# A change to a kernel

A Trainium2 kernel in raw Bass. Each change is traced through the code before it is run; then its result is given, and at the end why.

## The inputs

From the reference program:

~~~python
D_MODEL = 1024
BATCH = 1
SEQ = 2048
DEPTH = 1
DEC_BATCH = 1
DEC_SEQ = 64
PAST_LEN = 512
CHUNK = 64
EPS = 1e-6
GLA_HEADS = 4
GLA_DK = 64
GLA_DV = 128
GLA_KW = GLA_HEADS * GLA_DK
GLA_VW = GLA_HEADS * GLA_DV
GLA_RANK = 16
GLA_TAU = 16.0
POOL_WINDOWS = (2, 4, 8, 16)
POOL_GROUPS = 4
POOL_GW = 128
POOL_W = POOL_GROUPS * POOL_GW
POOL_BUF = 15
GDN_HEADS = 4
GDN_DK = 128
GDN_DV = 128
GDN_KW = GDN_HEADS * GDN_DK
GDN_VW = GDN_HEADS * GDN_DV
CONV_W = 4
GDN_CONV_CH = 2 * GDN_KW + GDN_VW
N_BRANCH = 3
SPLIT_SIZES = (GLA_KW, GLA_KW, GLA_VW, GLA_RANK, GLA_VW,
               POOL_W, POOL_W,
               GDN_CONV_CH, GDN_HEADS, GDN_HEADS, GDN_VW,
               N_BRANCH * D_MODEL)
D_IN = sum(SPLIT_SIZES)
kernel_name = 'hybrid_gla_pool_gdn_stream_step'
_drawn_inputs = setup_inputs
def setup_inputs(seed: int = 0) -> dict:
    key = jax.random.key(seed)
    ks = jax.random.split(key, 24)
    f32 = jnp.float32
    def nrm(k, shape, scale):
        return jax.random.normal(k, shape, f32) * scale
    dt = jnp.exp(jax.random.uniform(ks[21], (DEPTH, GDN_HEADS), f32, math.log(1e-3), math.log(1e-1)))
    return {
        'x_prompt': nrm(ks[0], (BATCH, SEQ, D_MODEL), 1.0),
        'x_sample': nrm(ks[1], (DEC_BATCH, DEC_SEQ, D_MODEL), 1.0),
        'state_gla': nrm(ks[2], (DEPTH, DEC_BATCH, GLA_HEADS, GLA_DK, GLA_DV), 0.3),
        'state_gdn': nrm(ks[3], (DEPTH, DEC_BATCH, GDN_HEADS, GDN_DK, GDN_DV), 0.1),
        'cache_gdn_conv': nrm(ks[4], (DEPTH, DEC_BATCH, CONV_W - 1, GDN_CONV_CH), 1.0),
        'cache_pool': nrm(ks[5], (DEPTH, DEC_BATCH, POOL_BUF, POOL_W), 1.0),
        'norm_pre': 1.0 + nrm(ks[6], (DEPTH, D_MODEL), 0.05),
        'w_in': nrm(ks[7], (DEPTH, D_MODEL, D_IN), D_MODEL ** -0.5),
        'gla_wf2': nrm(ks[8], (DEPTH, GLA_RANK, GLA_KW), GLA_RANK ** -0.5),
        'gla_bf': nrm(ks[9], (DEPTH, GLA_KW), 0.1),
        'gla_norm': 1.0 + nrm(ks[10], (DEPTH, GLA_VW), 0.05),
        'gla_wo': nrm(ks[11], (DEPTH, GLA_VW, D_MODEL), GLA_VW ** -0.5),
        'pool_w': nrm(ks[12], (DEPTH, POOL_GROUPS, POOL_GW, POOL_GW), POOL_GW ** -0.5),
        'pool_scale': 1.0 + nrm(ks[13], (DEPTH, POOL_W), 0.1),
        'pool_wo': nrm(ks[14], (DEPTH, POOL_W, D_MODEL), POOL_W ** -0.5),
        'gdn_conv': nrm(ks[15], (DEPTH, CONV_W, GDN_CONV_CH), CONV_W ** -0.5),
        'gdn_a_log': jnp.log(jax.random.uniform(ks[16], (DEPTH, GDN_HEADS), f32, 1.0, 16.0)),
        'gdn_dt_bias': dt + jnp.log(-jnp.expm1(-dt)),
        'gdn_norm': 1.0 + nrm(ks[17], (DEPTH, GDN_VW), 0.05),
        'gdn_wo': nrm(ks[18], (DEPTH, GDN_VW, D_MODEL), GDN_VW ** -0.5),
        'w_out': nrm(ks[19], (DEPTH, D_MODEL, D_MODEL), D_MODEL ** -0.5),
        'norm_post': 1.0 + nrm(ks[20], (DEPTH, D_MODEL), 0.05),
    }
def setup_inputs(seed=0):
    import zlib
    import numpy as np
    out = dict(_drawn_inputs(seed))
    spreads = {}
    factors = {}
    for name, (base, spread) in spreads.items():
        noise = np.random.default_rng([zlib.crc32(name.encode()), seed]).standard_normal(out[name].shape)
        drawn = base * np.exp(spread * noise) if base else spread * noise
        out[name] = jnp.asarray(drawn.astype(out[name].dtype))
    for name, factor in factors.items():
        out[name] = (out[name] * factor).astype(out[name].dtype)
    return out
~~~

## The kernel

This version passes the check below. Parts that the changes do not touch are left out, as marked.

~~~python
from contextlib import ExitStack
import concourse.bass as bass
from concourse import mybir
F32 = mybir.dt.float32
F32R = mybir.dt.float32r
ALU = mybir.AluOpType
ACT = mybir.ActivationFunctionType
P = 128
DM = 1024
KD = DM // P
NP_ = 2048
NS_ = 64
NT = NP_ + NS_
TILES = 6
TW = NT // TILES
HEADS = 4
CHUNKS = NP_ // P
EPS = 1e-6
LEVELS = 7
ROW = 2144
POOL_HALO = 15
CONV_HALO = 3
C_IDENT = 0
# ... lines 24 to 26 left out
M_UPPER = 0
# ... lines 28 to 35 stand in the diff
F_POOL = F_SILU + 8
# ... lines 37 to 42 stand in the diff
A_CONV = A_POOL + 4
A_GATE = A_CONV + 12
R_GLA_Q, R_GLA_K, R_GLA_V = 0, 2, 4
R_LOGF = 8
# ... lines 47 to 53 left out
AT_F, AT_G, AT_B = 0, 32, 64
# ... lines 55 to 58 left out
class Held:
    def __init__(self, nc):
        self.nc, self.semaphores = nc, []
    def add(self, semaphore):
        self.semaphores.append(semaphore)
        return semaphore
    def __enter__(self):
        return self
# ... lines 67 to 72 stand in the diff
    tiles = CHUNKS + 1
    with ExitStack() as ctx, Held(nc) as held:
        def sb(name, shape, dt=F32):
            return ctx.enter_context(nc.sbuf_tensor(name, shape, dt))
        def sem(name):
            return held.add(nc.alloc_semaphore(name))
# ... lines 79 to 82 left out
        sums = sb("sums", [P, 2])
# ... lines 84 to 87 left out
        ident = consts[:, C_IDENT:C_IDENT + P]
# ... lines 89 to 98 left out
        with nc.Block() as block:
# ... lines 100 to 113 left out
            def _(act):
# ... lines 115 to 123 left out
                                         scale=-0.5).then_inc(rstd_ready, 1)
# ... lines 125 to 130 stand in the diff
                    statistics(i * 2 + 1, i, 1)
# ... lines 132 to 164 left out
            def _(pe):
# ... lines 166 to 173 left out
                with pe.Fori(1, CHUNKS // 2) as i:
                    for u in range(2):
                        pe.wait_ge(lo_ready, i * 2 + (u - 1))
# ... lines 177 to 183 stand in the diff
        def sem(name):
            return held.add(nc.alloc_semaphore(name))
# ... lines 186 to 188 left out
        X = sb("row_x", [P, 2, ROW])
        Y = sb("row_y", [P, 2, ROW])
        T = sb("row_t", [P, ROW])
# ... lines 192 to 208 left out
        dense_ready = sem("dense_ready")
        act_free = sem("act_free")
# ... lines 211 to 237 left out
        gate_stored = [sem("gate_stored0"), sem("gate_stored1")]
        feat, gates, outs = d["feat"], d["gates"], d["branch_out"]
        PARAMS = 12 * 16
        with nc.Block() as block:
            @block.gpsimd
            def _(pool):
                def split(i, f, p):
                    pool.wait_ge(w_landed[p], i * 16 + 16)
                    raw = w_raw[:, p].rearrange("p (k m) -> p k m", k=KD)
                    nc.gpsimd.tensor_tensor(w_hi[:, p], raw, zeros, ALU.add).then_inc(w_high, 1)
                    pool.wait_ge(w_high, f + 1)
                    nc.gpsimd.tensor_tensor(w_lo[:, p], raw, w_hi[:, p].bitcast(F32),
                                            ALU.subtract).then_inc(w_split, 1)
                nc.gpsimd.memset(zero[:, :], 0.0).then_inc(zero_set, 1)
# ... lines 252 to 263 stand in the diff
                    pe.wait_ge(w_split, f + 1)
# ... lines 265 to 328 left out
                    square_sums(i * 2 + 2)
# ... lines 330 to 336 stand in the diff
            def _(act):
                def tiles(f, write):
# ... lines 339 to 344 stand in the diff
                def special(t, tile):
                    mm = nc.scalar.copy(X[:, 0, t * TW:(t + 1) * TW], tile)
                    mm.then_inc(act_free, 1)
# ... lines 348 to 420 left out
                def norm_exp(j, q_scale):
# ... lines 422 to 425 left out
                    else:
                        nc.scalar.activation(T[:, 0:NT], T[:, 0:NT], ACT.Exp,
                                             scale=-0.5).then_inc(norm_ready, 1)
# ... lines 429 to 434 stand in the diff
                    for t in range(TILES):
                        act.wait_ge(dense_ready, j * TILES + (F_CONV * TILES + t + 1))
# ... lines 437 to 456 left out
# ... lines 457 to 464 stand in the diff
                act.wait_ge(qkv_stored[1], 6 * 16)
# ... lines 466 to 472 stand in the diff
            @block.vector
            def _(dve):
# ... lines 475 to 627 left out
                conv_silu(9, 0, last=True)
                conv(10, 1, 5 * 16)
# ... lines 630 to 635 stand in the diff
                    sp.dma_start(w_raw[:, p], d["w_in"][bass.ds(f, 1)].rearrange("a p n -> p (a n)")) \
# ... lines 637 to 693 left out
                store(feat[:, R_GDN_V + 3], Y[:, 0, 0:NT], qkv_ready, 12, qkv_stored[0])
                sp.dma_start(d["new_pool_prompt"], pool_out[:, 0]).then_inc(caches_stored, 16)
# ... lines 696 to 714 stand in the diff
            return ctx.enter_context(nc.sbuf_tensor(name, shape, dt))
# ... lines 716 to 721 stand in the diff
# ... lines 722 to 728 left out
        M = sb("M", [P, HEADS, P])
        M0 = sb("M0", [P, HEADS, P])
        X = sb("X", [P, HEADS, P])
        XT = sb("XT", [P, HEADS, P])
        XTb = sb("XTb", [P, HEADS, P])
        Z = sb("Z", [P, HEADS, P])
# ... lines 735 to 740 left out
        U = sb("U", [P, HEADS, P])
        state = sb("state", [P, HEADS, P])
        b_sum = sb("b_sum", [P, 2, P])
# ... lines 744 to 750 stand in the diff
        gla_state = sb("gla_state", [P, HEADS, P])
# ... lines 752 to 776 stand in the diff
        z_ready = held.add(nc.alloc_semaphore("z_ready"))
        z_taken = held.add(nc.alloc_semaphore("z_taken"))
        x_products = held.add(nc.alloc_semaphore("x_products"))
# ... lines 780 to 785 stand in the diff
        state_landed = held.add(nc.alloc_semaphore("state_landed"))
        state_stored = held.add(nc.alloc_semaphore("state_stored"))
# ... lines 788 to 794 stand in the diff
# ... lines 795 to 800 left out
        def half_of(h):
            return slice(64 * (h % 2), 64 * (h % 2) + 64)
        def levels_of(n):
            return n.bit_length() - 1
        with nc.Block() as block:
            @block.sync
# ... lines 807 to 812 stand in the diff
                    now(sp, "out_ready", c)
# ... lines 814 to 829 stand in the diff
                sp.dma_start(d["new_gdn_prompt"].rearrange("h d v -> d h v"), state[:, :, :]).then_inc(state_stored, 16)
                for h in range(HEADS):
                    sp.dma_start(d["new_gla_prompt"][h], gla_state[half_of(h), h]).then_inc(state_stored, 16)
# ... lines 833 to 840 left out
                for h in range(HEADS):
                    sp.dma_start(d["new_gla_sample"][h], gla_state[half_of(h), h]).then_inc(state_stored, 16)
# ... lines 843 to 848 stand in the diff
# ... lines 849 to 851 left out
            def _(pe):
                matmul, transpose = nc.tensor.matmul, nc.tensor.transpose
# ... lines 854 to 859 stand in the diff
# ... lines 860 to 862 left out
                    mm.then_inc(S["vt"], 1)
                    before(pe, "dSg_taken", c)
# ... lines 865 to 873 stand in the diff
                                    upper[0:n, 0:n], start=True, stop=True)
                    mm.then_inc(S["grow"], 1)
# ... lines 876 to 881 left out
                    for h in range(HEADS):
# ... lines 883 to 901 stand in the diff
                    mm.then_inc(S["R"], 1)
                    def pairs(h):
                        rows = half_of(h)
                        b = h // 2
                        if h == 0:
                            now(pe, "KF_ready", c)
                            now(pe, "QF_ready", c)
# ... lines 909 to 949 stand in the diff
                    for h in range(HEADS):
                        matmul(ring[1][:, h, 0:n], gla_v[0:n, h], gla_att[0:n, h, 0:n], start=True, stop=False)
# ... lines 952 to 955 left out
                    now(pe, "XTb_ready", c)
# ... lines 957 to 962 stand in the diff
# ... lines 963 to 970 left out
                    mm.then_inc(S["dS"], 1)
# ... lines 972 to 980 stand in the diff
# ... lines 981 to 983 left out
            def _(act):
                copy, activation = nc.scalar.copy, nc.scalar.activation
                def head_norm(c, n, which, ready, taken, done):
                    s = sq[which][:, :, 0:n]
                    now(act, ready, c)
                    activation(s, ring[which][:, :, 0:n], ACT.Ln, bias=eps[:, 0:1], scale=1.0 / P) \
# ... lines 990 to 995 stand in the diff
                    before(act, "R_taken", c)
                    copy(v_tok[0:n], ring[1][0:n]).then_inc(S["vt_taken"], 1)
                    now(act, "grow", c)
                    before(act, "dec_args", c)
                    copy(g_row[:, :, 0:n], ring[0][:, :, 0:n]).then_inc(S["grow_taken"], 1)
                    now(act, "grow_taken", c)
# ... lines 1002 to 1007 stand in the diff
# ... lines 1008 to 1015 left out
# ... lines 1016 to 1021 stand in the diff
                    before(act, "outg_ready", c)
# ... lines 1023 to 1035 stand in the diff
                tt = nc.gpsimd.tensor_tensor
                def chunk(c, i, p, n):
                    I = inputs[:, p]
                    def over_heads(x):
                        return x.rearrange("p (a b) -> p a b", a=1).to_broadcast([n, HEADS, n])
# ... lines 1041 to 1064 left out
                    for b in range(2):
                        last = tt(QF[:, :, b, 0:n], q[:, :, b].to_broadcast([P, LEVELS + 1, n]),
                                  F[:, 0:LEVELS + 1, b, 0:n], ALU.mult)
# ... lines 1068 to 1073 stand in the diff
                    tt(out_sb[0][:, :, 0:n], oz[0][:, :, 0:n], sq[0][:, :, 0:n], ALU.mult).then_inc(S["out_ready"], 1)
# ... lines 1075 to 1080 left out
            def _(dve):
                tt, stt, cp = nc.vector.tensor_tensor, nc.vector.scalar_tensor_tensor, nc.vector.tensor_copy
                def chunk(c, i, p, n):
                    I = inputs[:, p]
                    L = levels_of(n)
                    def over_heads(x, m=HEADS):
                        return x.rearrange("p (a b) -> p a b", a=1).to_broadcast([n, m, n])
# ... lines 1088 to 1140 left out
                    now(dve, "vt_taken", c)
# ... lines 1142 to 1167 stand in the diff
                        now(dve, name + "_squared", c)
# ... lines 1169 to 1208 left out
def branch_phase(nc, d):
    K = 12
    TT = 256
    TILES_B = NP_ // TT
    with ExitStack() as ctx, Held(nc) as held:
        def sb(name, shape, dt=F32):
            return ctx.enter_context(nc.sbuf_tensor(name, shape, dt))
        def sem(name):
            return held.add(nc.alloc_semaphore(name))
# ... lines 1218 to 1223 left out
        gate = sb("gate", [P, 2, 12, TT])
# ... lines 1225 to 1228 left out
        wo_landed = [sem("wo_landed0"), sem("wo_landed1")]
# ... lines 1230 to 1235 stand in the diff
        outs, gates = d["branch_out"], d["gates"]
# ... lines 1237 to 1239 left out
        with nc.Block() as block:
# ... lines 1241 to 1278 left out
            def _(act):
                def tile(t, i, p, n):
                    act.wait_ge(o_landed, t * 16 + 16)
# ... lines 1282 to 1287 stand in the diff
                def tile(t, i, p, n):
# ... lines 1289 to 1305 left out
            def _(dve):
                def low(t, p, n):
                    dve.wait_ge(o_high, t + 1)
                    nc.vector.tensor_tensor(o_lo[:, p, :, 0:n], o_raw[:, :, 0:n],
                                            o_hi[:, p, :, 0:n].bitcast(F32), ALU.subtract).then_inc(o_split, 1)
# ... lines 1311 to 1317 stand in the diff
                    nc.vector.tensor_tensor(prod[:, m % 2, :, 0:n], y[:, m % 2, 0:3, 0:n], g,
                                            ALU.mult).then_inc(y_gated, 1)
# ... lines 1320 to 1352 left out
def output_phase(nc, d):
    with ExitStack() as ctx, Held(nc) as held:
        def sb(name, shape, dt=F32):
            return ctx.enter_context(nc.sbuf_tensor(name, shape, dt))
        def sem(name):
            return held.add(nc.alloc_semaphore(name))
# ... lines 1359 to 1386 left out
        with nc.Block() as block:
# ... lines 1388 to 1418 left out
            def _(act):
# ... lines 1420 to 1424 left out
                def statistics(t, p, n):
# ... lines 1426 to 1433 left out
# ... lines 1434 to 1439 stand in the diff
# ... lines 1440 to 1495 left out
            def _(pool):
                def tile(t, i, p, n):
# ... lines 1498 to 1501 left out
                    nc.gpsimd.tensor_tensor(result[0:n, p], normed[0:n, p], x_in[0:n, p],
                                            ALU.add).then_inc(result_ready, 1)
                per_tile(pool, tile)
# ... lines 1505 to 1516 stand in the diff
    import numpy as np
# ... lines 1518 to 1520 left out
    row, col = i[:, None], i[None, :]
    c[:, C_IDENT:C_IDENT + P] = np.eye(P)
    c[:, C_ONES:C_ONES + P] = 1
    c[:, C_CNT:C_CNT + 16] = 1.0 / (1 + np.arange(16))
# ... lines 1525 to 1536 stand in the diff
    x = {k: np.asarray(v) for k, v in x.items()}
# ... lines 1538 to 1607 left out
~~~

## The check

Each version is built for the chip and then run in the instruction-level simulator with its race detector on. The run must end, and the outputs must be finite and agree with the reference within bounds. A version can fail by a data race, a semaphore race, a deadlock, NaN or inf, wrong values, a read of memory that it has not written, or a refusal by the build. The simulator fills memory that was never written with NaN and refuses most reads of bytes that still belong to an earlier tile.

## Change 1, to the kernel above

~~~diff
--- before.py
+++ after.py
@@ -28,8 +28,9 @@
 M_NEG = M_UPPER + P
 M_POS = M_NEG + P
 M_LOW = M_POS + P
-M_LOWT = M_LOW + LEVELS * P
-M_END = M_LOWT + (LEVELS + 1) * P
+M_PAIRS = M_LOW + P
+HALF = P // 2
+M_END = M_PAIRS + LEVELS * HALF
 F_SPECIAL = 0
 F_COPY = 1
 F_SILU = F_COPY + 8
@@ -37,6 +38,9 @@
 F_CONV = F_POOL + 8
 F_GATE = F_CONV + 12
 F_END = F_GATE + 24
+LATE_GATES = CHUNKS
+EARLY_GATES = 24 - LATE_GATES
+F_LATE = F_GATE + EARLY_GATES
 A_SPECIAL = 0
 A_COPY = 1
 A_POOL = A_COPY + 8
@@ -67,6 +71,14 @@
     def __exit__(self, *error):
         self.nc.clear_and_free_semaphores(self.semaphores)
         self.nc.all_engine_barrier()
+def use_log_exp_tables(nc):
+    nc.scalar.preload_act_table_set("natural_log_exp_and_others")
+def second_halves(x, s):
+    return x.rearrange("p h (m t) -> p h m t", t=2 * s)[:, :, :, s:2 * s]
+def first_halves(x, s):
+    return x.rearrange("p h (m t) -> p h m t", t=2 * s)[:, :, :, 0:s]
+def halves_packed(x, s):
+    return x.rearrange("p h (m t) -> p h m t", t=s)
 def column(tensor, n):
     return tensor[:, n:n + 1] if isinstance(n, int) else tensor[:, bass.ds(n, 1)]
 def norm_phase(nc, d, hi, lo, consts):
@@ -125,6 +137,7 @@
                 def high(t, u, n=P):
                     act.wait_ge(turned_ready, t + 1)
                     nc.scalar.copy(hi[:, :, bass.ds(t * P, n)], turned[:, u, :, 0:n]).then_inc(hi_ready, 1)
+                use_log_exp_tables(nc)
                 act.wait_ge(eps_set, 1)
                 statistics(0, 0, 0)
                 with act.Fori(0, CHUNKS // 2) as i:
@@ -177,7 +190,7 @@
                         turn(i * 2 + u, u)
                 pe.wait_ge(lo_ready, CHUNKS - 1)
                 turn(CHUNKS, 0)
-def project_phase(nc, d, hi, lo, consts):
+def project_phase(nc, d, hi, lo, h_all, consts):
     with ExitStack() as ctx, Held(nc) as held:
         def sb(name, shape, dt=F32):
             return ctx.enter_context(nc.sbuf_tensor(name, shape, dt))
@@ -252,12 +265,12 @@
                 pool.wait_ge(zero_set, 1)
                 split(0, 0, 0)
                 split(0, 1, 1)
-                with pool.Fori(1, F_END // 2) as i:
+                with pool.Fori(1, F_LATE // 2) as i:
                     for p in range(2):
                         pool.wait_ge(dense_ready, i * (2 * TILES) + (p - 1) * TILES)
                         split(i, i * 2 + p, p)
-                pool.wait_ge(dense_ready, (F_END - 2) * TILES)
-                split(F_END // 2, F_END - 1, 0)
+                pool.wait_ge(dense_ready, (F_LATE - 2) * TILES)
+                split(F_LATE // 2, F_LATE - 1, 0)
             @block.tensor
             def _(pe):
                 def project(f, p, own, before):
@@ -330,7 +343,7 @@
                 conv_project(8, 1)
                 square_sums(7)
                 conv_project(9, 0)
-                with pe.Fori(0, 13) as i:
+                with pe.Fori(0, 1 + EARLY_GATES // 2) as i:
                     conv_project(i * 2 + 10, 1)
                     conv_project(i * 2 + 11, 0)
             @block.scalar
@@ -339,6 +352,7 @@
                     for t in range(TILES):
                         act.wait_ge(dense_ready, f * TILES + (t + 1))
                         write(t, dense[:, t % 2, 0:TW])
+                use_log_exp_tables(nc)
                 act.wait_ge(params_landed, PARAMS)
                 nc.scalar.activation(small[AT_G:AT_G + 4, S_NEGA:S_NEGA + 1],
                                      small[AT_G:AT_G + 4, S_NEGA:S_NEGA + 1], ACT.Exp).then_inc(act_done, 1)
@@ -429,6 +443,7 @@
                 def conv_slot(j, p, normed=None, square=True):
                     write = conv_block(p)
                     if normed is not None:
+                        use_log_exp_tables(nc)
                         for t in range(TILES):
                             norm_logs(j - 2, t)
                     at_least(act, conv_ready, j - 1)
@@ -457,8 +472,7 @@
                 conv_slot(11, 0, square=False)
                 def gate_block(i, f, p):
                     def write(t, tile):
-                        nc.scalar.activation(Y[:, p, t * TW:(t + 1) * TW], tile,
-                                             ACT.Sigmoid).then_inc(act_free, 1)
+                        nc.scalar.copy(Y[:, p, t * TW:(t + 1) * TW], tile).then_inc(act_free, 1)
                     tiles(f, write)
                 act.wait_ge(qkv_ready, 11)
                 conv_sigmoid(11, 0)
@@ -466,7 +480,7 @@
                 gate_block(0, F_GATE, 1)
                 act.wait_ge(qkv_stored[0], 6 * 16)
                 gate_block(0, F_GATE + 1, 0)
-                with act.Fori(1, 12) as i:
+                with act.Fori(1, EARLY_GATES // 2) as i:
                     for p in (1, 0):
                         act.wait_ge(gate_stored[p], i * 16)
                         gate_block(i, i * 2 + (F_GATE + 1 - p), p)
@@ -630,6 +644,11 @@
                 conv_silu(10, 1, last=True)
                 conv(11, 0, 5 * 16)
                 conv_silu(11, 0, last=True)
+                for t in range(TILES):
+                    dve.wait_ge(dense_ready, (F_LATE - 1) * TILES + t + 1)
+                    cols = slice(t * TW, (t + 1) * TW)
+                    nc.vector.tensor_tensor(h_all[:, :, cols], hi[:, :, cols].bitcast(F32),
+                                            lo[:, :, cols].bitcast(F32), ALU.add)
             @block.sync
             def _(sp):
                 def load(i, f, p):
@@ -696,19 +715,19 @@
                 sp.dma_start(d["new_pool_sample"], pool_out[:, 1]).then_inc(caches_stored, 16)
                 sp.dma_start(d["new_conv_prompt"], conv_out[:, 0]).then_inc(caches_stored, 16)
                 sp.dma_start(d["new_conv_sample"], conv_out[:, 1]).then_inc(caches_stored, 16)
-                with sp.Fori(0, 10) as i:
+                with sp.Fori(0, EARLY_GATES // 2 - 2) as i:
                     for p in (1, 0):
                         load_next(i * 2 + (F_GATE + 3 - p), p)
                         sp.wait_ge(act_free, i * (2 * TILES) + (A_GATE + 2 - p) * TILES)
                         sp.dma_start(gates[:, bass.ds(i * 2 + (1 - p), 1)].rearrange("p a n -> p (a n)"),
                                      Y[:, p, 0:NT]).then_inc(gate_stored[p], 16)
-                for n in range(20, 24):
+                for n in range(EARLY_GATES - 4, EARLY_GATES):
                     p = 1 - n % 2
                     store(gates[:, n], Y[:, p, 0:NT], act_free, (A_GATE + n + 1) * TILES, gate_stored[p])
                 sp.wait_ge(caches_stored, 4 * 16)
                 for p in range(2):
-                    sp.wait_ge(gate_stored[p], 12 * 16)
-def chunk_phase(nc, d, consts):
+                    sp.wait_ge(gate_stored[p], EARLY_GATES // 2 * 16)
+def chunk_phase(nc, d, consts, h_all):
     UPDATES = 2 * (LEVELS - 1) - 1
     with ExitStack() as ctx, Held(nc) as held:
         def sb(name, shape, dt=F32):
@@ -716,6 +735,8 @@
         def bank(name, shape=(P, HEADS, P)):
             return ctx.enter_context(nc.psum_tensor(name, list(shape), F32))
         masks = sb("masks", [P, M_END])
+        gate_w = sb("gate_w", [P, 2, KD, P])
+        gate_row = sb("gate_row", [P, 2, TW])
         eps = sb("chunk_eps", [P, 1])
         inputs = sb("inputs", [P, 2, R_END, P])
         decay_beta = sb("decay_beta", [P, 2, HEADS])
@@ -744,7 +765,7 @@
         F = sb("F", [P, LEVELS + 2, 2, P])
         KF = sb("KF", [P, LEVELS + 1, 2, P])
         QF = sb("QF", [P, LEVELS + 1, 2, P])
-        masked = sb("masked", [P, LEVELS + 1, P])
+        masked = sb("masked", [P, HEADS, LEVELS, HALF])
         gla_att = sb("gla_att", [P, HEADS, P])
         gla_v = sb("gla_v", [P, HEADS, P])
         gla_k = sb("gla_k", [P, 2, P])
@@ -752,25 +773,28 @@
         sq = [sb("sq_gdn", [P, HEADS, P]), sb("sq_gla", [P, HEADS, P])]
         oz = [sb("oz_gdn", [P, HEADS, P]), sb("oz_gla", [P, HEADS, P])]
         out_sb = [sb("out_gdn", [P, HEADS, P]), sb("out_gla", [P, HEADS, P])]
-        z_bank = bank("z_bank")
-        xt_bank = bank("xt_bank")
-        x_bank = bank("x_bank")
-        pair_bank = bank("pair_bank", (P, LEVELS + 1, P))
+        z_bank = bank("z_bank", (P, 512))[:, 0:HEADS * HALF].rearrange("p (h t) -> p h t", h=HEADS)
+        both_banks = bank("x_and_xt_bank", (P, 2, HEADS, HALF))
+        xt_bank, x_bank = both_banks[:, 0], both_banks[:, 1]
+        pair_bank = bank("pair_bank", (P, 8, HALF))
+        gate_bank = bank("gate_bank", (P, 2, 512))
         ring = [bank("ring0"), bank("ring1"), bank("ring2")]
         ident = consts[:, C_IDENT:C_IDENT + P]
         ones = consts[:, C_ONES:C_ONES + P]
         upper = masks[:, M_UPPER:M_UPPER + P]
-        ITEMS = ("gbt", "gcol", "vt", "kt", "grow", "KK", "QK", "vtg", "m0t", "R", "kdtg", "Og", "U", "O", "dS",
+        level_masks = masks[:, M_PAIRS:M_END].rearrange("p (l t) -> p l t", t=HALF)
+        ITEMS = ("gbt", "gcol", "vt", "kt", "grow", "KK", "QK", "vtg", "diag_even", "diag", "m0t", "R", "kdtg", "Og", "U", "O", "dS",
                  "dSg", "SSQ", "SSQg")
         PE_ = ITEMS
         DVE_ = ("gb_taken", "gcol_taken", "kt_taken", "KK_taken", "QK_taken", "m0t_taken", "R_taken",
                 "O_scaled", "Og_scaled", "dS_taken", "dSg_taken", "b_ready", "F_diffs", "KF_ready",
-                "XTb_ready", "gla_att_ready", "dcol_diff")
+                "XTb_ready", "dcol_diff",
+                "diag_taken")
         ACT_ = ("vt_taken", "grow_taken", "e_row_ready", "d_col_ready", "dec_qk_ready", "dec_kk_ready",
                 "vtg_taken", "kdtg_taken", "U_taken", "F_abs", "F_ready", "O_squared", "Og_squared", "SSQ_taken",
                 "SSQg_taken", "rs_ready", "rsg_ready")
         POOL_ = ("diff_ready", "dec_args", "M0_ready", "X_ready", "k_dec_ready", "q_dec_ready", "QF_ready",
-                 "out_ready", "outg_ready")
+                 "gla_att_ready", "out_ready", "outg_ready")
         EARLY = {"SSQ_taken", "SSQg_taken", "dSg_taken", "dSg", "dS_taken", "O", "Og", "out_ready", "outg_ready",
                  "R_taken", "dec_args", "KK_taken", "QK_taken", "QF_ready", "q_dec_ready", "kdtg"}
         S = {n: held.add(nc.alloc_semaphore(n)) for n in PE_ + DVE_ + ACT_ + POOL_}
@@ -780,6 +804,11 @@
         x_updated = held.add(nc.alloc_semaphore("x_updated"))
         pairs_ready = held.add(nc.alloc_semaphore("pairs_ready"))
         pairs_masked = held.add(nc.alloc_semaphore("pairs_masked"))
+        att_added = held.add(nc.alloc_semaphore("att_added"))
+        gate_w_landed = [held.add(nc.alloc_semaphore(f"gate_w_landed{p}")) for p in range(2)]
+        gate_ready = held.add(nc.alloc_semaphore("gate_ready"))
+        gate_taken = held.add(nc.alloc_semaphore("gate_taken"))
+        gate_stored = [held.add(nc.alloc_semaphore(f"late_gate_stored{p}")) for p in range(2)]
         in_landed = [held.add(nc.alloc_semaphore(f"in_landed{p}")) for p in range(2)]
         masks_landed = held.add(nc.alloc_semaphore("masks_landed"))
         eps_ready = held.add(nc.alloc_semaphore("eps_ready"))
@@ -788,7 +817,7 @@
         state_zero = held.add(nc.alloc_semaphore("state_zero"))
         out_stored = held.add(nc.alloc_semaphore("out_stored"))
         outg_stored = held.add(nc.alloc_semaphore("outg_stored"))
-        feat, outs = d["feat"], d["branch_out"]
+        feat, outs, gates = d["feat"], d["branch_out"], d["gates"]
         def now(eng, name, c):
             eng.wait_ge(S[name], c + (2 if name in EARLY else 1))
         def before(eng, name, c):
@@ -807,6 +836,16 @@
             def _(sp):
                 def load(c, p, n=P):
                     sp.dma_start(inputs[:, p, :, 0:n], feat[:, :, bass.ds(c * P, n)]).then_inc(in_landed[p], 16)
+                def load_gate_w(block, p):
+                    sp.dma_start(gate_w[:, p].rearrange("p k m -> p (k m)"),
+                                 d["w_in"][bass.ds(block + F_LATE, 1)].rearrange("a p n -> p (a n)")) \
+                        .then_inc(gate_w_landed[p], 16)
+                def store_gates(c):
+                    for t in range(TILES):
+                        sp.wait_ge(gate_taken, c * TILES + (t + 3))
+                        sp.dma_start(gates[:, bass.ds(c + EARLY_GATES, 1), t * TW:(t + 1) * TW]
+                                     .rearrange("p a n -> p (a n)"), gate_row[:, t % 2]) \
+                            .then_inc(gate_stored[t % 2], 16)
                 def store(c, n=P):
                     now(sp, "outg_ready", c)
                     sp.dma_start(outs[:, 0:4, bass.ds(c * P, n)], out_sb[1][:, :, 0:n]).then_inc(outg_stored, 16)
@@ -814,16 +853,24 @@
                     sp.dma_start(outs[:, 8:12, bass.ds(c * P, n)], out_sb[0][:, :, 0:n]).then_inc(out_stored, 16)
                 sp.sem_inc(out_stored, 16)
                 sp.sem_inc(outg_stored, 16)
+                for q in range(2):
+                    sp.sem_inc(gate_stored[q], 16)
                 load(0, 0)
+                load_gate_w(0, 0)
                 sp.dma_start(masks[:, :], d["masks"]).then_inc(masks_landed, 16)
                 load(1, 1)
+                load_gate_w(1, 1)
                 with sp.Fori(0, CHUNKS // 2 - 1) as i:
                     for p in range(2):
                         c = i * 2 + p
+                        store_gates(c)
+                        load_gate_w(i * 2 + (p + 2), p)
                         store(c)
                         load(i * 2 + (p + 2), p)
+                store_gates(CHUNKS - 2)
                 store(CHUNKS - 2)
                 load(CHUNKS, 0, NS_)
+                store_gates(CHUNKS - 1)
                 store(CHUNKS - 1)
                 now(sp, "dS_taken", CHUNKS - 1)
                 now(sp, "dSg_taken", CHUNKS - 1)
@@ -843,6 +890,8 @@
                 sp.wait_ge(state_stored, 10 * 16)
                 sp.wait_ge(out_stored, 16 * (CHUNKS + 2))
                 sp.wait_ge(outg_stored, 16 * (CHUNKS + 2))
+                for q in range(2):
+                    sp.wait_ge(gate_stored[q], 16 * (LATE_GATES * TILES // 2 + 1))
             def per_chunk(eng, chunk):
                 with eng.Fori(0, CHUNKS // 2) as i:
                     chunk(i * 2, i, 0, P)
@@ -854,6 +903,21 @@
                 def chunk(c, i, p, n):
                     I = inputs[:, p]
                     L = levels_of(n)
+                    sample = isinstance(c, int) and c == CHUNKS
+                    steps = [0]
+                    def gate_products(count):
+                        for g in range(steps[0], 0 if sample else steps[0] + count):
+                            t, k = g // KD, g % KD
+                            if g == 0:
+                                pe.wait_ge(gate_w_landed[p], i * 16 + 16)
+                            if k == 0:
+                                pe.wait_ge(gate_taken, c * TILES + (t + 1))
+                            mm = matmul(gate_bank[:, t % 2, 0:TW], gate_w[:, p, k],
+                                        h_all[:, k, t * TW:(t + 1) * TW], start=(k == 0), stop=(k == KD - 1))
+                            if k == KD - 1:
+                                mm.then_inc(gate_ready, 1)
+                        steps[0] += count
+                    gate_products(4)
                     pe.wait_ge(in_landed[p], i * 16 + 16)
                     before(pe, "SSQ_taken", c)
                     transpose(ring[0][0:n, 0], I[:, R_GB, 0:n], ident).then_inc(S["gbt"], 1)
@@ -865,9 +929,11 @@
                     for h in range(HEADS):
                         mm = transpose(ring[2][0:n, h], I[:, R_GDN_K + h, 0:n], ident)
                     mm.then_inc(S["kt"], 1)
+                    gate_products(2)
                     now(pe, "gb_taken", c)
                     matmul(ring[0][0:n, 1, 0:HEADS], upper[0:n, 0:n], decay_beta[0:n, 0, :],
                            start=True, stop=True).then_inc(S["gcol"], 1)
+                    gate_products(2)
                     now(pe, "gcol_taken", c)
                     for h in range(HEADS):
                         mm = matmul(ring[0][:, h, 0:n], decay_beta[0:n, 0, h:h + 1].to_broadcast([n, P]),
@@ -883,19 +949,22 @@
                         mm = matmul(ring[2][0:n, h, 0:n], I[:, R_GDN_K + h, 0:n], I[:, R_GDN_Q + h, 0:n],
                                     start=True, stop=True)
                     mm.then_inc(S["QK"], 1)
+                    gate_products(2)
                     now(pe, "grow_taken", c)
                     for h in range(HEADS):
                         mm = transpose(ring[0][0:n, h], I[:, R_GLA_V + h, 0:n], ident)
                     mm.then_inc(S["vtg"], 1)
+                    gate_products(6)
                     now(pe, "M0_ready", c)
                     now(pe, "KK_taken", c)
                     for h in range(HEADS):
                         mm = transpose(ring[1][0:n, h, 0:n], M0[0:n, h, 0:n], ident[0:n, 0:n])
                     mm.then_inc(S["m0t"], 1)
+                    gate_products(2)
                     now(pe, "QK_taken", c)
                     now(pe, "k_dec_ready", c)
                     before(pe, "dS_taken", c)
-                    if isinstance(c, int) and c == CHUNKS:
+                    if sample:
                         pe.wait_ge(state_landed, 5 * 16)
                     for h in range(HEADS):
                         mm = matmul(ring[2][0:n, h], k_dec[:, h, 0:n], state[:, h], start=True, stop=True)
@@ -909,41 +978,59 @@
                             pe.wait_ge(pairs_masked, c * HEADS + 1)
                         else:
                             pe.wait_ge(pairs_masked, c * HEADS + h + 1)
-                        matmul(pair_bank[0:n, 0, 0:n], I[rows, R_GLA_K + b, 0:n], I[rows, R_GLA_Q + b, 0:n],
-                               start=True, stop=True)
                         for l in range(L):
-                            mm = matmul(pair_bank[0:n, l + 1, 0:n], KF[rows, l, b, 0:n], QF[rows, l + 1, b, 0:n],
+                            s = 1 << l
+                            mm = matmul(halves_packed(pair_bank[0:n, l:l + 1, 0:n // 2], s)[:, 0],
+                                        KF[rows, l, b, 0:n], second_halves(QF[rows, l + 1, b:b + 1, 0:n], s)[:, 0],
                                         start=True, stop=True)
                         mm.then_inc(pairs_ready, 1)
+                    def own_pairs(first, signal):
+                        for h in (first, first + 2):
+                            rows, b = half_of(h), h // 2
+                            mm = matmul(ring[0][0:n, h, 0:n], I[rows, R_GLA_K + b, 0:n], I[rows, R_GLA_Q + b, 0:n],
+                                        start=True, stop=True)
+                        mm.then_inc(S[signal], 1)
+                    def first_pairs():
+                        now(pe, "vtg_taken", c)
+                        own_pairs(0, "diag_even")
+                        pairs(0)
+                        now(pe, "diag_even", c)
+                        own_pairs(1, "diag")
                     def key_turns():
-                        now(pe, "vtg_taken", c)
+                        now(pe, "diag_taken", c)
                         for b in range(2):
                             mm = transpose(ring[0][0:n, b], KF[:, LEVELS, b, 0:n], ident)
                         mm.then_inc(S["kdtg"], 1)
-                    between = {0: lambda: pairs(0), 1: lambda: pairs(1), 2: lambda: pairs(2),
+                    between = {0: first_pairs, 1: lambda: pairs(1), 2: lambda: pairs(2),
                                3: lambda: pairs(3), 4: key_turns}
                     for l in range(1, L):
+                        s = 1 << l
+                        gate_products(2)
                         if l == 1:
                             now(pe, "m0t_taken", c)
                             now(pe, "X_ready", c)
                         else:
                             pe.wait_ge(x_updated, c * UPDATES + 2 * (l - 1))
                         for h in range(HEADS):
-                            mm = matmul(z_bank[0:n, h, 0:n], M[0:n, h, 0:n], XT[0:n, h, 0:n], start=True, stop=True)
+                            mm = matmul(halves_packed(z_bank[0:n, h:h + 1, 0:n // 2], s)[:, 0], M[0:n, h, 0:n],
+                                        second_halves(XT[0:n, h:h + 1, 0:n], s)[:, 0], start=True, stop=True)
                         mm.then_inc(z_ready, 1)
                         if l - 1 in between:
                             between[l - 1]()
+                        gate_products(1)
                         pe.wait_ge(z_taken, c * (LEVELS - 1) + l)
                         for h in range(HEADS):
-                            mm = matmul(xt_bank[0:n, h, 0:n], X[0:n, h, 0:n], Z[0:n, h, 0:n],
-                                        start=True, stop=True)
+                            mm = matmul(halves_packed(xt_bank[0:n, h:h + 1, 0:n // 2], s)[:, 0], X[0:n, h, 0:n],
+                                        second_halves(Z[0:n, h:h + 1, 0:n], s)[:, 0], start=True, stop=True)
                         if l < L - 1:
                             for h in range(HEADS):
-                                mm = matmul(x_bank[0:n, h, 0:n], Z[0:n, h, 0:n], X[0:n, h, 0:n],
+                                mm = matmul(halves_packed(x_bank[0:n, h:h + 1, 0:n // 2], s)[:, 0],
+                                            Z[0:n, h, 0:n], first_halves(X[0:n, h:h + 1, 0:n], s)[:, 0],
                                             start=True, stop=True)
                         mm.then_inc(x_products, 1)
                     if L - 1 < 5:
                         key_turns()
+                    gate_products(4)
                     now(pe, "gla_att_ready", c)
                     now(pe, "m0t_taken", c)
                     before(pe, "dSg_taken", c)
@@ -957,6 +1044,7 @@
                     for h in range(HEADS):
                         mm = matmul(ring[2][0:n, h], XTb[0:n, h, 0:n], rhs[0:n, h], start=True, stop=True)
                     mm.then_inc(S["U"], 1)
+                    gate_products(3)
                     now(pe, "kdtg_taken", c)
                     now(pe, "q_dec_ready", c)
                     now(pe, "U_taken", c)
@@ -972,9 +1060,11 @@
                     for h in range(HEADS):
                         mm = matmul(ring[2][:, h], gla_k[0:n, h // 2], gla_v[0:n, h], start=True, stop=True)
                     mm.then_inc(S["dSg"], 1)
+                    gate_products(3)
                     now(pe, "O_scaled", c)
                     now(pe, "O_squared", c)
                     matmul(ring[0][:, :, 0:n], ones, sq[0][:, :, 0:n], start=True, stop=True).then_inc(S["SSQ"], 1)
+                    gate_products(2)
                     now(pe, "dS_taken", c)
                     matmul(ring[1][:, :, 0:n], ones, sq[1][:, :, 0:n], start=True, stop=True).then_inc(S["SSQg"], 1)
                 pe.wait_ge(masks_landed, 16)
@@ -990,6 +1080,12 @@
                         .then_inc(S[taken], 1)
                     now(act, taken, c)
                     activation(s, s, ACT.Exp, scale=-0.5).then_inc(S[done], 1)
+                def gates_out(c, t):
+                    if isinstance(c, int) and c == CHUNKS:
+                        return
+                    act.wait_ge(gate_ready, c * TILES + (t + 1))
+                    act.wait_ge(gate_stored[t % 2], c * (TILES // 2 * 16) + (t // 2 + 1) * 16)
+                    copy(gate_row[:, t % 2], gate_bank[:, t % 2, 0:TW]).then_inc(gate_taken, 1)
                 def chunk(c, i, p, n):
                     L = levels_of(n)
                     now(act, "vt", c)
@@ -1002,6 +1098,7 @@
                     before(act, "dS_taken", c)
                     before(act, "q_dec_ready", c)
                     activation(e_row[:, :, 0:n], g_row[:, :, 0:n], ACT.Exp).then_inc(S["e_row_ready"], 1)
+                    gates_out(c, 0)
                     now(act, "dcol_diff", c)
                     activation(d_col[0:n], d_col[0:n], ACT.Exp).then_inc(S["d_col_ready"], 1)
                     now(act, "dec_args", c)
@@ -1016,6 +1113,8 @@
                     now(act, "vtg", c)
                     before(act, "dSg", c)
                     copy(gla_v[0:n], ring[0][0:n]).then_inc(S["vtg_taken"], 1)
+                    for t in range(1, 4):
+                        gates_out(c, t)
                     now(act, "kdtg", c)
                     copy(gla_k[0:n], ring[0][0:n, 0:2]).then_inc(S["kdtg_taken"], 1)
                     now(act, "Og", c)
@@ -1023,13 +1122,17 @@
                     activation(sq[1][:, :, 0:n], ring[1][:, :, 0:n], ACT.Square).then_inc(S["Og_squared"], 1)
                     now(act, "U", c)
                     copy(U[0:n], ring[2][0:n]).then_inc(S["U_taken"], 1)
+                    gates_out(c, 4)
                     now(act, "O", c)
                     before(act, "out_ready", c)
                     activation(sq[0][:, :, 0:n], ring[0][:, :, 0:n], ACT.Square).then_inc(S["O_squared"], 1)
                     head_norm(c, n, 0, "SSQ", "SSQ_taken", "rs_ready")
+                    gates_out(c, 5)
                     head_norm(c, n, 1, "SSQg", "SSQg_taken", "rsg_ready")
+                use_log_exp_tables(nc)
                 act.wait_ge(eps_ready, 1)
                 preload(act, ACT_)
+                act.sem_inc(gate_taken, 2)
                 per_chunk(act, chunk)
             @block.gpsimd
             def _(pool):
@@ -1068,6 +1171,18 @@
                     last.then_inc(S["QF_ready"], 1)
                     tt(q_dec[:, :, 0:n], I[:, R_GDN_Q:R_GDN_Q + 4, 0:n], e_row[:, :, 0:n],
                        ALU.mult).then_inc(S["q_dec_ready"], 1)
+                    now(pool, "diag_taken", c)
+                    pool.wait_ge(pairs_masked, c * HEADS + (HEADS + 1))
+                    L = levels_of(n)
+                    for l in range(L):
+                        s = 1 << l
+                        own = second_halves(gla_att[0:n, :, 0:n], s)
+                        ins = tt(own, own, halves_packed(masked[0:n, :, l, 0:n // 2], s), ALU.add)
+                        if l < L - 1:
+                            ins.then_inc(att_added, 1)
+                            pool.wait_ge(att_added, c * (LEVELS - 1) + (l + 1))
+                        else:
+                            ins.then_inc(S["gla_att_ready"], 1)
                     now(pool, "rs_ready", c)
                     now(pool, "O_scaled", c)
                     pool.wait_ge(out_stored, c * 16 + 16)
@@ -1142,26 +1257,30 @@
                     tt(rhs[0:n], v_tok[0:n], ring[2][0:n], ALU.subtract).then_inc(S["R_taken"], 1)
                     def take_pairs(h):
                         dve.wait_ge(pairs_ready, c * HEADS + h + 1)
-                        lt = masks[0:n, M_LOWT:M_END].rearrange("p (l t) -> p l t", t=P)[:, 0:L + 1, 0:n]
-                        tt(masked[0:n, 0:L + 1, 0:n], pair_bank[0:n, 0:L + 1, 0:n], lt,
-                           ALU.mult).then_inc(pairs_masked, 1)
-                        dve.wait_ge(pairs_masked, c * HEADS + h + 2)
-                        last = nc.vector.tensor_reduce(
-                            gla_att[0:n, h, 0:n], masked[0:n, 0:L + 1, 0:n].rearrange("p l t -> p t l"),
-                            mybir.AxisListType.X, ALU.add)
-                        if h == HEADS - 1:
-                            last.then_inc(S["gla_att_ready"], 1)
+                        tt(masked[0:n, h, 0:L, 0:n // 2], pair_bank[0:n, 0:L, 0:n // 2],
+                           level_masks[0:n, 0:L, 0:n // 2], ALU.mult).then_inc(pairs_masked, 1)
                     for l in range(1, L):
+                        s = 1 << l
+                        if l < L - 1:
+                            nc.vector.memset(first_halves(Z[0:n, :, 0:n], s), 0.0)
                         dve.wait_ge(z_ready, c * (LEVELS - 1) + l)
-                        lt = masks[0:n, M_LOWT + (l + 1) * P:M_LOWT + (l + 1) * P + n]
-                        tt(Z[0:n, :, 0:n], z_bank[0:n, :, 0:n], over_heads(lt), ALU.mult).then_inc(z_taken, 1)
+                        level = level_masks[0:n, l:l + 1, 0:n // 2].to_broadcast([n, HEADS, n // 2])
+                        tt(second_halves(Z[0:n, :, 0:n], s), halves_packed(z_bank[0:n, :, 0:n // 2], s),
+                           halves_packed(level, s), ALU.mult).then_inc(z_taken, 1)
+                        if l == 1:
+                            now(dve, "diag", c)
+                            tt(gla_att[0:n, :, 0:n], ring[0][0:n, :, 0:n], over_heads(ident[0:n, 0:n]),
+                               ALU.mult).then_inc(S["diag_taken"], 1)
                         if l <= HEADS:
                             take_pairs(l - 1)
                         dve.wait_ge(x_products, c * (LEVELS - 1) + l)
-                        tt(XT[0:n, :, 0:n], XT[0:n, :, 0:n], xt_bank[0:n, :, 0:n], ALU.subtract).then_inc(x_updated, 1)
+                        new = second_halves(XT[0:n, :, 0:n], s)
+                        tt(new, new, halves_packed(xt_bank[0:n, :, 0:n // 2], s),
+                           ALU.subtract).then_inc(x_updated, 1)
                         if l < L - 1:
-                            tt(X[0:n, :, 0:n], X[0:n, :, 0:n], x_bank[0:n, :, 0:n], ALU.subtract) \
-                                .then_inc(x_updated, 1)
+                            new = first_halves(X[0:n, :, 0:n], s)
+                            tt(new, new, halves_packed(x_bank[0:n, :, 0:n // 2], s),
+                               ALU.subtract).then_inc(x_updated, 1)
                     dve.wait_ge(x_updated, c * UPDATES + 2 * (L - 1) - 1)
                     tt(XTb[0:n, :, 0:n], XT[0:n, :, 0:n], per_token(beta, n), ALU.mult).then_inc(S["XTb_ready"], 1)
                     def scale_outputs(name, which, z):
@@ -1230,6 +1349,7 @@
         wo_high, wo_split = sem("wo_high"), sem("wo_split")
         o_landed, o_high, o_split = sem("o_landed"), sem("o_high"), sem("o_split")
         gate_landed = [sem("gate_landed0"), sem("gate_landed1")]
+        gates_open = sem("gates_open")
         y_ready, y_gated = sem("y_ready"), sem("y_gated")
         part_ready, merged_ready = sem("part_ready"), sem("merged_ready")
         merged_stored = [sem("merged_stored0"), sem("merged_stored1")]
@@ -1282,6 +1402,10 @@
                     if not (isinstance(t, int) and t < 2):
                         act.wait_ge(y_ready, (t - 1) * KD)
                     nc.scalar.copy(o_hi[:, p, :, 0:n], o_raw[:, :, 0:n]).then_inc(o_high, 1)
+                    for half in range(2):
+                        act.wait_ge(gate_landed[half], t * 16 + 16)
+                        g = gate[:, half, :, 0:n]
+                        nc.scalar.activation(g, g, ACT.Sigmoid).then_inc(gates_open, 1)
                 per_tile(act, tile)
             @block.tensor
             def _(pe):
@@ -1311,7 +1435,7 @@
                 def gated(t, m, n):
                     dve.wait_ge(y_ready, t * KD + (m + 1))
                     if m % 4 == 0:
-                        dve.wait_ge(gate_landed[m // 4], t * 16 + 16)
+                        dve.wait_ge(gates_open, t * 2 + (m // 4 + 1))
                     if not (isinstance(t, int) and t == 0 and m < 2):
                         dve.wait_ge(merged_ready, t * KD + (m - 1))
                     g = gate[:, m // 4, 3 * (m % 4):3 * (m % 4) + 3, 0:n]
@@ -1434,6 +1558,7 @@
                     act.wait_ge(log_ready, t + 1)
                     nc.scalar.activation(stat[0:n, p, 2:3], stat[0:n, p, 1:2], ACT.Exp,
                                          scale=-0.5).then_inc(rstd_ready, 1)
+                use_log_exp_tables(nc)
                 act.wait_ge(eps_set, 1)
                 high(0, 0, 0, P)
                 high(1, 0, 1, P)
@@ -1505,12 +1630,14 @@
 def program(nc, d):
     with ExitStack() as ctx:
         consts = ctx.enter_context(nc.sbuf_tensor("constants", [P, C_END], F32))
+        h_offset = nc.sbuf_base
+        h_all = nc.alloc_sbuf_tensor_at("h_all", [P, KD, NT], F32, offset=h_offset)
+        hi = ctx.enter_context(nc.sbuf_tensor("h_hi", [P, KD, NT], F32R))
         with ExitStack() as early:
-            hi = early.enter_context(nc.sbuf_tensor("h_hi", [P, KD, NT], F32R))
             lo = early.enter_context(nc.sbuf_tensor("h_lo", [P, KD, NT], F32R))
             norm_phase(nc, d, hi, lo, consts)
-            project_phase(nc, d, hi, lo, consts)
-        chunk_phase(nc, d, consts)
+            project_phase(nc, d, hi, lo, h_all, consts)
+        chunk_phase(nc, d, consts, h_all)
     branch_phase(nc, d)
     output_phase(nc, d)
 def shape_constants():
@@ -1525,12 +1652,12 @@
     m[:, M_UPPER:M_UPPER + P] = row <= col
     m[:, M_NEG:M_NEG + P] = np.where(row <= col, 0, -1e30)
     m[:, M_POS:M_POS + P] = np.where(row > col, 0, 1e30)
-    m[:, M_LOWT:M_LOWT + P] = np.eye(P)
     for n in range(LEVELS):
         s = 1 << n
         low = (row // (2 * s) == col // (2 * s)) & (row // s % 2 == 1) & (col // s % 2 == 0)
-        m[:, M_LOW + n * P:M_LOW + (n + 1) * P] = low
-        m[:, M_LOWT + (n + 1) * P:M_LOWT + (n + 2) * P] = low.T
+        if n == 0:
+            m[:, M_LOW:M_LOW + P] = low
+        m[:, M_PAIRS + n * HALF:M_PAIRS + (n + 1) * HALF] = low.T[:, i // s % 2 == 1]
     return c, m
 def laid_out(x):
     import numpy as np
~~~

### Trace

1. Hunks in order.
- Masks: `M_PAIRS`, `HALF` = 64, `M_END` = 960.
- `LATE_GATES` = 16, `EARLY_GATES` = 8, `F_LATE` = 37 + 8 = 45.
- View helpers; `use_log_exp_tables` in four phases.
- `project_phase`: Pool, PE, ACT and SP loops stop at block 44; gates copied raw; DVE writes `h_all = hi + lo`.
- `chunk_phase` SBUF: `gate_w`, `gate_row`, reshaped `masked`.
- PSUM: `z_bank`, `both_banks`, `pair_bank`, `gate_bank`.
- Semaphores: `diag_even`, `diag`, `diag_taken`, `att_added`, `gate_*`; `gla_att_ready` moves to Pool.
- SP `load_gate_w`, `store_gates`; PE `gate_products`, half-width matmuls, `own_pairs`; ACT `gates_out`; Pool level adds; DVE `Z` memset and diagonal.
- `branch_phase`: sigmoid in place, `gates_open`.
- `program`: `h_all` at `hi`'s offset; packed masks.

2. Do the shortened projection loops agree?
- PE `Fori(0, 5)` ends at conv index 19, block 25 + 19 = 44.
- Pool `Fori(1, 22)` splits up to 43; the tail waits `dense_ready` 43·6 = 258 and splits 44.
- ACT `Fori(1, 4)` ends at `F_GATE + 7`.
- SP stores gates 0 to 3 in the loop and 4 to 7 in the tail: four per slot, final wait 64.
- The last `load_next` argument is `F_GATE + 5`, two short of the last block. In the passing code it was `F_GATE + 21` against a last block of +23, the same gap of two. `load_next` itself is left out.

3. Does `h_all` overwrite `hi` under PE?
- Tile t waits `dense_ready` 44·6 + t + 1 = 265 to 270, the last block's tile t. The Trainium skill's TensorE page states that matmuls start and end in program order, so all earlier reads of those columns are complete.
- PE's remaining reads touch later columns. Shape and element size match `hi`, so those are disjoint bytes.
- All six tiles are written under the name `h_all` before `chunk_phase` reads it.
- The six adds carry no increment. `all_engine_barrier()` in `Held.__exit__` stands between them and the first gate matmul. The Trainium skill does not say how that barrier treats in-flight writes, so this stays open.

4. PSUM sum: `z_bank` 2048 B, `both_banks` 2·4·64·4 = 2048, `pair_bank` 8·64·4 = 2048, `gate_bank` 4096, rings 6144. The total is 16384 B, exactly 8 banks, every tensor whole banks. A gate output of 352 columns fits one bank. SBUF gains 67584 + 8192 + 2816 + 3072 B and loses 5376 B of masks; the total cannot be formed, as `R_END` is left out.

5. Gate step count: 4+2+2+2+6+2 = 18, then 6 levels × 3 = 18, then 4+3+3+2 = 12. The sum is 48 = 6 tiles × 8. For the sample the range is empty, and `gates_out` returns early.

6. Gate handshake. `gate_taken` starts at 2.
- PE tile t waits c·6 + t + 1, the copy of tile t − 2 in the same bank. For c = 0, t = 2 the wait is 3, meaning one copy.
- ACT waits `gate_stored[t%2]` at c·48 + (t//2 + 1)·16. For c = 0, t = 0 that is 16, the preload; for t = 2 it is 32; for c = 15, t = 5 it is 768, preload plus 47 stores. The final 784 equals 16·49.
- Store t + 2 waits on a copy that waited on store t, so one DMA per semaphore is in flight.
- `load_gate_w(c+2, p)` follows the wait c·6 + 8, the copy of tile 5, which follows the last matmul on `gate_w[:, p]`. Blocks run 45 to 60, gate rows 8 to 23.

7. Can the gate waits form a cycle?
- g = 16 needs copy 0; tile 0 closes at g = 7, before `grow`, which ACT needs earlier.
- g = 24 (l = 3) needs copy 1, placed after `vtg_taken`; tile 1 closes at g = 15.
- g = 32 needs copy 2, ready at g = 23.
- Copy 3 needs g = 31, issued at l = 5 just before `key_turns`, and ACT's `kdtg` wait comes after it.
- Copy 4 (g = 39) follows `U`; copy 5 (g = 47) lies between `SSQ` and `SSQg` on both engines.
Each wait points backwards in PE's order.

8. Shared bank of `xt_bank` and `x_bank`: `x_products` sits on the last matmul into either half, and DVE reads both after it. PE next writes the bank after `x_updated` at c·11 + 2(l − 1), which counts both subtractions. Every matmul has `start=True, stop=True`, so cleared bits harm nothing.

9. `own_pairs` writes `ring[0]` from two row tiles, which the PSUM page of the Trainium skill forbids at the same time. `now(pe, "diag_even", c)` separates them. `vtg_taken` precedes the writes, and `key_turns` now waits `diag_taken`, which also implies `vtg_taken`. All four heads of `ring[0][0:n, :, 0:n]` are written before DVE's read, which has one PSUM input.

10. The `Z` memset has no wait in front of it. Is it clear of PE's reads? DVE has already passed `x_products` of level l − 1, or of the previous chunk's last level, which also follows the earlier `z_taken` write. The memset and its neighbour `tt` write disjoint halves. PE's full read of `Z` is released by `z_taken` on the `tt` alone. The skill gives DVE a strict FIFO queue but no explicit completion order, which leaves a small doubt. At l = L − 1 only second halves are read.

11. `gla_att` and `masked`. The old DVE wait c·4 + h + 2 after its own increment shows a preload of 1, so Pool's c·4 + 5 means four heads masked. The removed reduce took that self-wait with it. Pool's overlapping adds are chained by `att_added`: 1 to 6 for c = 0, 97 to 101 for the sample with L = 6. DVE's rewrites in chunk c + 1 follow `diag` and `pairs_ready`, issued after PE passed `gla_att_ready` and ran the `Og` matmuls of chunk c. Pool touches SBUF only.

12. Values. The old slot l + 1 held `low.T` of level l, nonzero only in second-half columns, exactly those packed. `XᵀZ` is nonzero only in `Z`'s second halves. `ZᵀX` draws on first-half rows of a block-diagonal `X`, so only first-half columns change. For n = 64 and s ≤ 32 the first 32 packed columns are the right ones. The diagonal comes from `ident`.

13. `branch_phase`: ACT waits `gate_landed[half]` at t·16 + 16, and DVE waits `gates_open` at 2t + 1 and 2t + 2. All 24 blocks are stored raw and get one sigmoid. The SP reload waits and loop order are left out.

14. Weighing. No printed line yields a certain fault: the counts, banks and cycles all close. The riskiest new access is the aliased write of `h_all` over `hi`, closed against PE by `dve.wait_ge(dense_ready, (F_LATE - 1) * TILES + t + 1)` and against the next phase by the barrier. The remaining doubts, in the order they would be met, are the builder's handling of the alias and of SBUF space, the unsignalled adds, and the memset. The forecast is a pass.

Verdict before the run: it passes the check (chance of passing: 64 in 100).

### Result

The version passed the check.

## Why change 1 passed

A near version failed with a data race:

~~~text
PsumBankConflict: PSUM bank conflict (core 0): PE WRITE(ring0) and the earlier PE WRITE(ring0) both use PSUM bank 5, partitions 0-31, and nothing orders them: the earlier instruction is PE instruction #6759 and engine PE is only synchronized with PE instructions through #6746. PSUM collision: two Tensor Engine matmuls from different row tiles (stationary operands at SBUF partitions 0 and 64, tiling mode 64x128) write the same PSUM bank quadrant (partitions 0-127 and 0-127) without ordering. The PE array runs different row tiles of one tiling mode concurrently; on trn2 this is NRT error 1004 (PSUM_COLLISION) at 4 or more fp32 columns per matmul and silently wrong sums at 1-2 columns.
[cut]
~~~

From that version to this one:

~~~diff
--- before.py
+++ after.py
@@ -784,5 +784,5 @@
         upper = masks[:, M_UPPER:M_UPPER + P]
         level_masks = masks[:, M_PAIRS:M_END].rearrange("p (l t) -> p l t", t=HALF)
-        ITEMS = ("gbt", "gcol", "vt", "kt", "grow", "KK", "QK", "vtg", "diag", "m0t", "R", "kdtg", "Og", "U", "O", "dS",
+        ITEMS = ("gbt", "gcol", "vt", "kt", "grow", "KK", "QK", "vtg", "diag_even", "diag", "m0t", "R", "kdtg", "Og", "U", "O", "dS",
                  "dSg", "SSQ", "SSQg")
         PE_ = ITEMS
@@ -985,11 +985,16 @@
                                         start=True, stop=True)
                         mm.then_inc(pairs_ready, 1)
-                    def own_pairs():
-                        now(pe, "vtg_taken", c)
-                        for h in range(HEADS):
+                    def own_pairs(first, signal):
+                        for h in (first, first + 2):
                             rows, b = half_of(h), h // 2
                             mm = matmul(ring[0][0:n, h, 0:n], I[rows, R_GLA_K + b, 0:n], I[rows, R_GLA_Q + b, 0:n],
                                         start=True, stop=True)
-                        mm.then_inc(S["diag"], 1)
+                        mm.then_inc(S[signal], 1)
+                    def first_pairs():
+                        now(pe, "vtg_taken", c)
+                        own_pairs(0, "diag_even")
+                        pairs(0)
+                        now(pe, "diag_even", c)
+                        own_pairs(1, "diag")
                     def key_turns():
                         now(pe, "diag_taken", c)
@@ -997,5 +1002,5 @@
                             mm = transpose(ring[0][0:n, b], KF[:, LEVELS, b, 0:n], ident)
                         mm.then_inc(S["kdtg"], 1)
-                    between = {0: lambda: (own_pairs(), pairs(0)), 1: lambda: pairs(1), 2: lambda: pairs(2),
+                    between = {0: first_pairs, 1: lambda: pairs(1), 2: lambda: pairs(2),
                                3: lambda: pairs(3), 4: key_turns}
                     for l in range(1, L):
~~~

The easiest place to break is the new diagonal product into `ring[0]`. `half_of(h)` gives rows 0:64 for even heads and 64:128 for odd heads, so the stationary operand `I[rows, R_GLA_K + b, 0:n]` alternates between two row tiles. `ring[0]` is 4·128·4 = 2048 B, one bank, and every head writes its partitions 0:n.

The rule comes from the Trainium skill's PSUM page, and the message states it too: different row tiles of one tiling mode may not write one PSUM bank quadrant at the same time, and queue order does not keep them apart.

The near version looped `for h in range(HEADS)` with one increment after the last matmul. The message names two PE writes to `ring0`, bank 5, from stationary operands at partitions 0 and 64, the earlier being #6759, with PE synchronized only through #6746. These are likely heads 0 and 1.

This version issues heads 0 and 2 together, puts `diag_even` on the second of those matmuls, and runs `now(pe, "diag_even", c)` before heads 1 and 3. `diag_even` is not in `EARLY`, so the wait is c + 1, this chunk's increment. `pair_bank` also alternates row tiles from head to head; there `pe.wait_ge(pairs_masked, c * HEADS + h + 1)` orders them, as in the passing kernel. A run on the chip: not run.

The trace in hindsight. Step 9 decided it: two row tiles into `ring[0]`, closed by `now(pe, "diag_even", c)`. Step 14 ranked the `h_all` alias above it. Step 2 rested on the left-out `load_next`, step 3 on the barrier's behaviour, step 11 on an inferred preload of 1, step 13 on left-out reload waits; step 4 formed no SBUF total. The result settles, for the build and simulator only, SBUF space, the alias, the unsignalled adds and the `Z` memset.

To carry over. When a change adds matmuls of one tiling mode whose stationary operands start at different partitions (here 0 and 64) and write one PSUM bank quadrant, check that a PE wait that implies the earlier row tile's completion (here on `diag_even`, or on `pairs_masked` for `pair_bank`) or an explicit drain stands between the two groups; program order alone does not separate them.
